# A change to a kernel

A Trainium2 kernel in raw Bass for eight cores. Each change is traced through the code before it is run; then its result is given, and at the end why.

## The inputs

From the reference program:

~~~python
D_MODEL = 2048
BATCH = 4
SEQ = 2048
DEPTH = 1
DEC_BATCH = 4
DEC_SEQ = 8192
N_MEM = 256
D_MIX = D_MODEL
EPS = 1e-6
SSD_WIDTH = D_MIX // 2
SSD_HEAD_DIM = 64
SSD_HEADS = SSD_WIDTH // SSD_HEAD_DIM
SSD_GROUPS = 2
SSD_STATE = 128
SSD_CHUNK = 128
D_CONV = 5
CONV_CH = SSD_WIDTH + 2 * SSD_GROUPS * SSD_STATE
DT_MIN = 1e-3
DT_MAX = 1e-1
ATT_WIDTH = D_MIX // 4
ATT_HEAD_DIM = 64
ATT_HEADS = ATT_WIDTH // ATT_HEAD_DIM
ATT_KV_HEADS = 2
WINDOW = 128
BLOCK = 128
MEM_WIDTH = D_MIX - SSD_WIDTH - ATT_WIDTH
MEM_HEADS = 4
MEM_HEAD_DIM = MEM_WIDTH // MEM_HEADS
IN_SIZES = (CONV_CH, SSD_WIDTH, 2 * SSD_HEADS,
            ATT_HEADS * ATT_HEAD_DIM, ATT_KV_HEADS * ATT_HEAD_DIM, ATT_KV_HEADS * ATT_HEAD_DIM, ATT_WIDTH,
            MEM_WIDTH, MEM_WIDTH)
D_IN = sum(IN_SIZES)
def setup_inputs(seed: int = 0) -> dict:
    key = jax.random.key(seed)
    ks = jax.random.split(key, 24)
    f32 = jnp.float32
    def nrm(k, shape, scale):
        return jax.random.normal(k, shape, f32) * scale
    u = jax.random.uniform(ks[8], (DEPTH, 2, SSD_HEADS), f32)
    dt0 = jnp.exp(u * (math.log(DT_MAX) - math.log(DT_MIN)) + math.log(DT_MIN))
    return {
        'x_prompt': nrm(ks[0], (BATCH, SEQ, D_MODEL), 1.0),
        'x_sample': nrm(ks[1], (DEC_BATCH, DEC_SEQ, D_MODEL), 1.0),
        'mem_prompt': nrm(ks[2], (BATCH, N_MEM, D_MODEL), 1.0),
        'mem_sample': nrm(ks[3], (DEC_BATCH, N_MEM, D_MODEL), 1.0),
        'norm_g': 1.0 + nrm(ks[4], (DEPTH, D_MODEL), 0.02),
        'w_in': nrm(ks[5], (DEPTH, D_MODEL, D_IN), D_MODEL ** -0.5),
        'conv_w': nrm(ks[6], (DEPTH, D_CONV, CONV_CH), D_CONV ** -0.5),
        'conv_b': nrm(ks[7], (DEPTH, CONV_CH), 0.02),
        'dt_bias': dt0 + jnp.log(-jnp.expm1(-dt0)),
        'a_log': jnp.log(jax.random.uniform(ks[9], (DEPTH, 2, SSD_HEADS), f32, minval=1.0, maxval=16.0)),
        'd_skip': 1.0 + nrm(ks[10], (DEPTH, SSD_HEADS), 0.02),
        'ssd_norm_g': 1.0 + nrm(ks[11], (DEPTH, SSD_WIDTH), 0.02),
        'q_norm_g': 1.0 + nrm(ks[12], (DEPTH, ATT_HEAD_DIM), 0.02),
        'k_norm_g': 1.0 + nrm(ks[13], (DEPTH, ATT_HEAD_DIM), 0.02),
        'sink': nrm(ks[14], (DEPTH, ATT_HEADS), 0.5),
        'mem_norm_g': 1.0 + nrm(ks[15], (DEPTH, D_MODEL), 0.02),
        'w_mem_kv': nrm(ks[16], (DEPTH, D_MODEL, 2 * MEM_WIDTH), D_MODEL ** -0.5),
        'mq_norm_g': 1.0 + nrm(ks[17], (DEPTH, MEM_HEAD_DIM), 0.02),
        'mk_norm_g': 1.0 + nrm(ks[18], (DEPTH, MEM_HEAD_DIM), 0.02),
        'w_out': nrm(ks[19], (DEPTH, D_MIX, D_MODEL), D_MIX ** -0.5),
    }
~~~

## The kernel

This version passes the check below. Parts that the changes do not touch are left out, as marked.

~~~python
import numpy as np
from contextlib import ExitStack
import concourse.bass as bass
import concourse.mybir as mybir
from concourse.bass_utils import run_bass_kernel_spmd
F32 = mybir.dt.float32
BF16 = mybir.dt.bfloat16
AF = mybir.ActivationFunctionType
ALU = mybir.AluOpType
AX = mybir.AxisListType
D = 2048
KC = 16
NMEM = 256
EPS = 1e-6
XF, XB, XW, XS, BT, BC, SB, REC = 0, 1024, 2048, 3072, 4096, 4352, 4864, 5888
HALF_TOK, HALF_OUT, HALF_MEM, HALVES = 0, 13, 21, 25
GROUP_HALVES = {"kv": (0,), "q": (1, 2), "mq": (3, 4)}
# ... lines 18 to 27 left out
class Sig:
# ... lines 29 to 38 left out
    def at(self, *event):
        if self.counting:
            return self.sem, self.value.get(event, 0)
        return self.sem, self.value[event]
# ... lines 43 to 63 left out
    def tensor_tensor(self, *a, **k):
        return self
    def scalar_tensor_tensor(self, *a, **k):
        return self
# ... lines 68 to 81 left out
    def wait_ge(self, *a, **k):
        return self
    def then_inc(self, *a, **k):
        return self
def build_program(segs):
# ... lines 87 to 94 left out
    xs = [din(f"x{i}", [T, D]) for i, (T, H) in enumerate(segs)]
    mems = [din(f"mem{i}", [NMEM, D]) for i in range(nseg)]
    w_feat = din("w_feat", [12, 128, KC, 128])
    w_big = din("w_big", [HALVES, 128, 4096])
    w_dt = din("w_dt", [128, KC, 32])
    g_norm = din("g_norm", [128, KC])
    g_ssd = din("g_ssd", [128, 8])
    g_mem = din("g_mem", [128, KC])
# ... lines 103 to 114 left out
    ys = [nc.dram_tensor(f"y{i}", [H, D], F32, kind="ExternalOutput").ap() for i, (T, H) in enumerate(segs)]
    wb = nc.dram_tensor("wb", [HALVES, 128, 4096], BF16, kind="Internal").ap()
    hn_st = nc.dram_tensor("hn_st", [n_own + nseg, 128, KC, 128], BF16, kind="Internal").ap()
    ck_st = nc.dram_tensor("ck_st", [n_own, 128, REC], BF16, kind="Internal").ap()
    dt_st = nc.dram_tensor("dt_st", [n_own, 128, 96], F32, kind="Internal").ap()
    with ExitStack() as es:
        def sb(name, shape, dt, stack=es):
            return stack.enter_context(nc.sbuf_tensor(name, list(shape), dt))
# ... lines 123 to 125 left out
        def sig(name, by=1):
            s = Sig(es.enter_context(nc.semaphore(name)), by)
            sigs.append(s)
            return s
        def bank(name):
            s = Bank(es.enter_context(nc.semaphore(name)))
            sigs.append(s)
# ... lines 133 to 145 left out
        with ExitStack() as sweep_a:
            cmat_f = sb("cmat_f", [128, 3, 128], F32, sweep_a)
            wf = sb("wf", [128, 12, KC, 128], BF16, sweep_a)
            hnT = sb("hnT", [128, 8, KC, 128], BF16, sweep_a)
            xin = sb("xin", [128, 2, D], F32, sweep_a)
# ... lines 151 to 158 left out
            hn = sb("hn", [128, D], BF16, sweep_a)
# ... lines 160 to 164 left out
            tot = sb("tot", [128, 4, 32], F32, sweep_a)
            dend = sb("dend", [128, 4, 32], F32, sweep_a)
            onesf = sb("onesf", [128, 128], F32, sweep_a)
            wdt_f = bg_in[:, 0, 0:512].rearrange("p (k n) -> p k n", n=32)
            wdt = sb("wdt", [128, KC, 32], BF16, sweep_a)
            gn = sb("gn", [128, KC], F32, sweep_a)
            gs = sb("gs", [128, KC], F32, sweep_a)
            gm = sb("gm", [128, KC], F32, sweep_a)
            convw = sb("convw_s", [128, 12, 5], F32, sweep_a)
# ... lines 174 to 186 stand in the diff
        E = sb("E", [128, 16, 128], BF16)
        PT = sb("PT", [128, 2, 3, 512], BF16)
        PmT = sb("PmT", [128, 2, 512], BF16)
        CBm = sb("CBm", [128, 2, 2, 128], BF16)
        yo = sb("yo", [128, 512], F32)
        yg = sb("yg", [128, 1024], F32)
        oall = sb("oall", [128, D], BF16)
        S = sb("S", [128, 1024], F32)
        Sbf = sb("Sbf", [128, 1024], BF16)
# ... lines 196 to 199 left out
        sq = sb("sq", [128, 512], F32)
# ... lines 201 to 247 left out
        p_unit = sig("p_unit")
# ... lines 249 to 285 left out
        v_y = sig("v_y")
# ... lines 287 to 319 left out
        conv_no = {k: n for n, k in enumerate(sorted(conv_at, key=lambda k: (conv_at[k], feat_no[k])))}
        convs_of = {}
        for k_ in conv_no:
            convs_of.setdefault(conv_at[k_], []).append(k_)
# ... lines 324 to 326 left out
        for si_, ti_ in AT:
            last_ = max(conv_at[si_, ti_, cb_] for cb_ in feats_of(si_, ti_) if (si_, ti_, cb_) in conv_at)
            j_ = max(last_ + 1, free_from)
            for c_ in (3, 2, 1, 0):
                chunk_no[si_, 4 * ti_ + c_] = len(chunk_no)
                chunk_steps.setdefault(j_, []).append(("tr", si_, 4 * ti_ + c_))
                if 4 * ti_ + c_:
                    chunk_steps.setdefault(j_ + 2, []).append(("st", si_, 4 * ti_ + c_))
# ... lines 335 to 339 left out
        for (si_, ch_), n_ in chunk_no.items():
            if 0 < ch_ <= own[si_]:
                d_sb_before[n_], before_ = before_, n_
# ... lines 343 to 347 left out
        for q_ in range(n_quarters):
            prep_of.setdefault(prep_slots[q_ * len(prep_slots) // n_quarters], []).append(q_)
# ... lines 350 to 354 left out
        def dtk(p):
            return AT[p]
        BTL = [(si, ti) for si in range(nseg) for ti in range(own_tiles[si])]
        CH = [(si, ch) for si in range(nseg) for ch in range(own[si])]
        ob_of = {k: n for n, k in enumerate(CH)}
        def keys_of(si, ch):
            NB = segs[si][0] // 128
            return [kb for kb in (ch - 1, ch, ch + 1) if 0 <= kb < NB]
        def kv_no(si, blk):
            return own_base[si] + si + blk
# ... lines 365 to 370 stand in the diff
            if t >= 0 and (t + 1 == len(BTL) or BTL[t + 1][0] != BTL[t][0]):
                kvs.append((BTL[t][0], own[BTL[t][0]]))
            kvs += nxt
            out += [[(("kv", 0),) + k for k in kvs[i:i + 2]] for i in range(0, len(kvs), 2)]
            out += [[(("q", 0),) + k] for k in nxt]
# ... lines 376 to 382 stand in the diff
        waiting = []
        def put_slot(units, steps):
            global_ntr = list(waiting)
            waiting.clear()
            for unit in units:
                plan_b.append(("unit", unit))
            for unit in global_ntr:
                plan_b.append(("ntr", unit))
            plan_b.extend(steps)
            for unit in units:
                if unit[0][0] in ("kv", "q", "mq", "mk"):
                    plan_b.append(("scale", unit))
                    waiting.append(unit)
        MEMB = [(si, mb) for si in range(nseg) for mb in range(2)]
# ... lines 397 to 417 stand in the diff
            put_slot(slot_, [])
        unit_no, group_no, group_key, group_last, group_first, half_no, load_no = {}, {}, [], {}, {}, {}, []
        norm_unit, ntr_no, res_no = {}, {}, {}
        for stage_ in plan_b:
            if stage_[0] == "unit":
                unit_ = stage_[1]
                unit_no[unit_] = len(unit_no)
                if not group_key or group_key[-1] != unit_[0]:
                    group_key.append(unit_[0])
                    group_first[len(group_key) - 1] = unit_
                group_no[unit_] = len(group_key) - 1
                group_last[len(group_key) - 1] = unit_
                if unit_[0][0] == "o":
                    res_no[unit_] = len(res_no)
                if unit_[0][0] in ("kv", "q", "mq", "mk"):
                    norm_unit[unit_] = len(norm_unit)
# ... lines 434 to 438 left out
        for g_, key_ in enumerate(group_key):
# ... lines 440 to 444 left out
        for ob_, (si_, ch_) in enumerate(CH):
            kbs_ = keys_of(si_, ch_)
            uses_ = [("cb",)] + [("s", 0, kb) for kb in kbs_[:2]] + [("s", 0, kb) for kb in kbs_[2:]] + [("s", 1, kb) for kb in kbs_]
            uses_ += [("seg", hq) for hq in range(4)] + [("pv", 0), ("pv", 1), ("ms", 0), ("ms", 1), ("mpv", 0), ("mpv", 1)]
            uses_ += [("y", 0), ("off", 0, 0), ("off", 0, 1), ("y", 1), ("off", 1, 0), ("off", 1, 1), ("st", 0), ("st", 1)]
            for use_ in uses_:
                acc_of[(ob_,) + use_] = turn % 4
# ... lines 452 to 485 left out
        def sp_setup(e):
# ... lines 487 to 498 left out
            for t_, d_, n_ in ((dtb_bc, dtb_d, "dtb"), (A_bc, alog_d, "alog"), (dskip_bc, dskip_d, "dskip"), (gq_bc, gq_d, "gq"),
                               (gk_bc, gk_d, "gk"), (esink, sink_d, "sink"), (gmq_bc, gmq_d, "gmq"), (gmk_bc, gmk_d, "gmk")):
                e.dma_start(out=t_[:], in_=d_.partition_broadcast(128)).then_inc(*d_const(n_))
# ... lines 502 to 518 left out
        def sp_chunk(e, kind, si, ch):
            n = chunk_no[si, ch]
            if kind == "tr" and ch < own[si]:
                ob, c, p = ob_of[si, ch], ch % 4, AT.index((si, ch // 4))
                e.wait_ge(*A[2 + conv_no[si, ch // 4, 11] % 2].at("cv", si, ch // 4, 11))
# ... lines 524 to 530 left out
            if kind == "st" and ch <= own[si]:
                e.wait_ge(*a_Sa.at(n))
                e.dma_start(out=ck_st[ob_of[si, ch - 1], :, SB:REC], in_=Sa_bf[:]).then_inc(*d_sb(n))
        def sp_sweep_a(e):
            sp_setup(e)
            for j in range(n_slots):
# ... lines 537 to 542 left out
                for step in chunk_steps.get(j - 1, []):
                    sp_chunk(e, *step)
                for q in prep_of.get(j, []):
# ... lines 546 to 548 left out
            for step in chunk_steps.get(n_slots - 1, []):
                sp_chunk(e, *step)
        def pe_norm(e, n):
            e.wait_ge(*a_hn.at(n))
            for h in range(2):
                e.wait_ge(*T[h].free_for("hn", n))
                for k in range(8 * h, 8 * h + 8):
                    ins = e.transpose(out=pv[:, k, :], in_=hn[:, k * 128:(k + 1) * 128], identity=identb)
                ins.then_inc(*p_hnT(n, h))
        def pe_feat(e, j):
# ... lines 559 to 566 left out
            s0 = p % 2 * 4
            n = 1 if halo_only(si, ti, cb) else 4
            for k in range(KC):
                ins = e.matmul(psA[j % 2][:, 0:n * 128].rearrange("p (s n) -> p s n", n=128), lhsT=wf[:, cb, k, :], rhs=hnT[:, s0:s0 + n, k, :],
                               start=k == 0, stop=k == KC - 1)
            ins.then_inc(*p_feat(j))
        def pe_conv(e, si, ti, cb):
# ... lines 574 to 579 left out
            for k in range(5):
                ins = e.matmul(psA[2 + n % 2][:], lhsT=Dw[:, cb, k, :], rhs=u[:, j % 15, k:k + 512], start=k == 0, stop=k == 4)
            ins.then_inc(*p_conv(si, ti, cb))
        def pe_dt(e, p):
# ... lines 584 to 587 left out
            for i in range(4):
                for k in range(KC):
                    ins = e.matmul(pd[:, i, :], lhsT=hnT[:, p % 2 * 4 + i, k, :], rhs=wdt[:, k, :], start=k == 0, stop=k == KC - 1)
            ins.then_inc(*p_dt(p))
        def pe_cum(e, p):
# ... lines 593 to 595 left out
            for i in range(4):
                for j, lh in enumerate((Tf_f, Tb_f, onesf[:])):
                    ins = e.matmul(pc[:, i, j, :], lhsT=lh, rhs=dq[:, p % 3, i, 0, :], start=True, stop=True)
            ins.then_inc(*p_cum(p))
        def pe_chunk_a(e, kind, si, ch):
            n, p, c = chunk_no[si, ch], AT.index((si, ch // 4)), ch % 4
            if kind == "tr":
                e.wait_ge(*A[2 + conv_no[si, ch // 4, 9] % 2].at("cv", si, ch // 4, 9))
                for h, cbs, use in ((0, range(8), "x"), (1, range(8, 10), "bt")):
                    e.wait_ge(*T[h].free_for(use, n))
                    for cb in cbs:
                        ins = e.transpose(out=psT[:, cb * 128:(cb + 1) * 128], in_=cv[:, p % 2, cb, c * 128:(c + 1) * 128], identity=identb)
                    ins.then_inc(*p_ctr(n, h))
# ... lines 609 to 615 left out
        def pe_sweep_a(e):
# ... lines 617 to 620 left out
            for j in range(n_slots):
# ... lines 622 to 624 left out
                for key in convs_of.get(j, []):
# ... lines 626 to 632 left out
                for step in chunk_steps.get(j, []):
# ... lines 634 to 695 left out
        def act_chunk_a(e, kind, si, ch):
            n = chunk_no[si, ch]
# ... lines 698 to 707 left out
            elif ch <= own[si]:
                e.wait_ge(*Y[1].at("S", n))
                if d_sb_before.get(n) is not None:
                    e.wait_ge(*d_sb.at(d_sb_before[n]))
                e.activation(out=Sa_bf[:], in_=Sa[:], func=AF.Copy).then_inc(*a_Sa(n))
        def act_sweep_a(e):
# ... lines 714 to 720 left out
            for j in range(n_slots):
# ... lines 722 to 727 left out
                for key in convs_of.get(j, []):
# ... lines 729 to 735 left out
                for step in chunk_steps.get(j, []):
# ... lines 737 to 741 left out
        def dve_wf(e, cb):
            e.wait_ge(*d_wf[cb % 2].at(cb))
            e.tensor_tensor(out=wf[:, cb], in0=wf_stage(cb), in1=bc(gn[:], [128, KC, 128], 2), op=ALU.mult).then_inc(*v_wf(cb))
        def dve_Dw(e, cb):
            for k in range(5):
                ins = e.tensor_scalar_mul(out=Dw[:, cb, k, :], in0=cmat_f[:, 0, :], scalar1=convw[:, cb, k:k + 1])
            if cb == 11:
                ins.then_inc(*v_Dw())
        def dve_dt(e, p):
# ... lines 751 to 753 left out
            e.tensor_tensor(out=dtmp[:], in0=psY[:, 512:640].rearrange("p (c n) -> p c n", n=32), in1=bc(dtb_bc[:], [128, 4, 32], 1),
                            op=ALU.add).then_inc(*Y[1]("dt", p))
# ... lines 756 to 766 left out
        def dve_dts(e, p):
            if p < len(AT):
                e.wait_ge(*a_dt.at("dtv", p))
                e.tensor_tensor(out=dq[:, p % 3, :, 0, :], in0=dq[:, p % 3, :, 3, :], in1=bc(A_bc[:], [128, 4, 32], 1), op=ALU.mult).then_inc(*v_dt("a4", p))
            if p:
                e.wait_ge(*a_dt.at("end", p - 1))
                e.tensor_tensor(out=dq[:, (p - 1) % 3, :, 4, :], in0=dq[:, (p - 1) % 3, :, 3, :], in1=dend[:], op=ALU.mult).then_inc(*v_dt("wgt", p - 1))
        def dve_bg(e, q):
# ... lines 775 to 779 left out
            e.tensor_tensor(out=bg_out[:].rearrange("p (k n) -> p k n", n=width), in0=bg_in[:, q % 2, :].rearrange("p (k n) -> p k n", n=width),
                            in1=bc(gcol, [128, k, width], 2), op=ALU.mult).then_inc(*v_bg(q))
        def dve_chunk_a(e, kind, si, ch):
            n, p, c = chunk_no[si, ch], AT.index((si, ch // 4)), ch % 4
            if kind == "tr":
# ... lines 785 to 790 left out
                def scaled(out, by):
                    return e.tensor_tensor(out=heads64(out), in0=heads64(xtok[:]), in1=bc(by, [128, 16, 64], 2), op=ALU.mult)
                if ch:
# ... lines 794 to 796 left out
                if ch < own[si]:
# ... lines 798 to 803 left out
            else:
                opening = ch == segs[si][0] // 128 - 1
# ... lines 806 to 810 left out
                if not opening:
                    e.wait_ge(*a_dt.at("end", p))
                    e.tensor_tensor(out=heads64(Sa[:]), in0=heads64(Sa[:]), in1=bc(dq[:, p % 3, c, 2, 16:32], [128, 16, 64], 2), op=ALU.mult).then_inc(*v_Sa("mul", n))
                    e.wait_ge(*v_Sa.at("mul", n))
                for g in range(2):
                    gs_ = slice(g * 512, (g + 1) * 512)
                    e.wait_ge(*p_sta.at(n, g))
                    if opening:
                        e.tensor_copy(out=Sa[:, gs_], in_=psY[:, gs_]).then_inc(*Y[g]("S", n))
                    else:
                        e.tensor_tensor(out=Sa[:, gs_], in0=Sa[:, gs_], in1=psY[:, gs_], op=ALU.add).then_inc(*Y[g]("S", n))
        def dve_sweep_a(e):
# ... lines 823 to 825 left out
            e.tensor_tensor(out=wdt[:], in0=wdt_f, in1=bc(gn[:], [128, KC, 32], 2), op=ALU.mult).then_inc(*v_par("wdt"))
# ... lines 827 to 832 left out
            e.tensor_tensor(out=gq_bc[:], in0=gq_bc[:], in1=gk_bc[:], op=ALU.mult)
            e.tensor_tensor(out=gmq_bc[:], in0=gmq_bc[:], in1=gmk_bc[:], op=ALU.mult).then_inc(*v_par("gains"))
            e.wait_ge(*v_par.at("gains"))
            for j in range(n_slots):
# ... lines 837 to 851 left out
                for step in chunk_steps.get(j, []):
                    dve_chunk_a(e, *step)
                for q in prep_of.get(j, []):
                    dve_bg(e, q)
        def pool_norm(e, n):
# ... lines 857 to 860 left out
            e.tensor_scalar(out=r, in0=ssx[:, n % 2:n % 2 + 1], scalar1=1.0 / D, scalar2=EPS, op0=ALU.mult, op1=ALU.add).then_inc(*g_rx("mean", n))
# ... lines 862 to 884 left out
            for j in range(n_slots):
                p, si, ti, cb = slot_a(j)
                if j < n_feat and p + 1 < len(AT) and cb in (0, 2, 4, 6):
                    pool_norm(e, 4 * p + 4 + cb // 2)
                if j < n_feat:
                    pool_u(e, j)
        def unit_psum(u):
            b = unit_no[u] % 2
            return Y[b], psY[:, b * 512:(b + 1) * 512]
# ... lines 894 to 900 stand in the diff
            return rec[:, m % 2, 0:4096].bitcast(F32)
        def ntr_psum(u):
            b = ntr_no[u] % 2
            return T[b], psT[:, b * 1024:b * 1024 + 512]
        def score_split(ob):
            si, ch = CH[ob]
            uses = [(g, kb) for g in range(2) for kb in keys_of(si, ch)]
            return (uses[:2], uses[2:5], uses[5:]) if len(uses) == 6 else (uses[:2], uses[2:], [])
        def opening(ob):
            return CH[ob][1] == 0
        def closing(ob):
            return CH[ob][1] == own[CH[ob][0]] - 1
        def acc(ob, *use):
            return A[acc_of[(ob,) + use]], psA[acc_of[(ob,) + use]]
        def last_reader(n):
            for si in range(nseg):
                if n <= kv_no(si, own[si]):
                    return ob_of[si, min(n - kv_no(si, 0) + 1, own[si] - 1)]
        def kv_unit(si, blk):
            return ("kv", 0), si, blk
        def head_shape(u):
            return {"kv": (2, 64), "q": (8, 64), "mq": (4, 128), "mk": (4, 128)}[u[0][0]]
        def sp_group(e, g):
            if g < len(group_key):
                for i, h in enumerate(half_no[g]):
                    if h >= 4:
                        e.wait_ge(*p_unit.at(group_last[half_group[h - 4]]))
                    e.dma_start(out=wring[:, h % 4, :], in_=wb[halves_of(group_key[g])[i]]).then_inc(*d_w[h % 4](h))
        def sp_hn_back(e, ob):
            si, blk = CH[ob]
            e.dma_start(out=hnB[:, ob % 4], in_=hn_st[kv_no(si, blk)]).then_inc(*d_hn[ob % 4](ob))
        def sp_hn_beyond(e, si):
            e.dma_start(out=hnL[:], in_=hn_st[kv_no(si, own[si])]).then_inc(*d_hn[4](si))
        def sp_rec(e, ob):
            if ob < len(CH):
# ... lines 936 to 947 left out
        def sp_sweep_b(e):
# ... lines 949 to 957 left out
            e.dma_start(out=zs[:].rearrange("p a n -> p (a n)")[:, 0:6144].bitcast(F32).rearrange("p (a n) -> p a n", n=512), in_=alibi_d).then_inc(*d_alibi())
            for m, (si, mb) in enumerate(MEMB):
# ... lines 960 to 963 left out
            for ob in range(2):
                e.wait_ge(*a_hn.at("m", len(MEMB) - 2 + ob))
                sp_rec(e, ob)
            for stage in plan_b:
                if stage[0] == "unit":
                    u = stage[1]
                    g = group_no[u]
                    if u == group_first[g] and g:
                        sp_group(e, g + 1)
# ... lines 973 to 979 stand in the diff
                        e.wait_ge(*p_unit.at(u))
                        sp_hn_beyond(e, u[1] + 1)
                if stage[0] == "s1" and stage[1]:
                    sp_rec(e, stage[1] + 1)
            for s in d_y:
                e.wait_ge(*s.all())
        def pe_unit(e, u):
            (kind, i), si, blk = u
            g = group_no[u]
# ... lines 989 to 991 left out
            if kind in ("mk", "mv"):
                src = oT[:, MEMB.index((si, blk))]
                for h in range(2):
                    e.wait_ge(*T[h].at("hn", "m", MEMB.index((si, blk))))
            elif kind == "o":
                src = oT_of(unit_ob(u))
                for h in range(2):
                    e.wait_ge(*T[h].at("o", unit_ob(u)))
# ... lines 1000 to 1002 left out
            else:
                src = hnB[:, unit_ob(u) % 4]
                e.wait_ge(*d_hn[unit_ob(u) % 4].at(unit_ob(u)))
            Yb, psum = unit_psum(u)
            e.wait_ge(*Yb.free_for("unit", u))
            halves = half_no[g]
            for k in range(KC):
                if kind == "kv":
                    ins = e.matmul(psum[:, 0:256], lhsT=src[:, k, :], rhs=wring[:, halves[0] % 4, k * 256:(k + 1) * 256], start=k == 0, stop=k == KC - 1)
                else:
                    ins = e.matmul(psum, lhsT=src[:, k, :], rhs=wring[:, halves[k // 8] % 4, k % 8 * 512:(k % 8 + 1) * 512], start=k == 0, stop=k == KC - 1)
            ins.then_inc(*p_unit(u))
        def pe_ntr(e, u):
            n = norm_unit[u]
            e.wait_ge(*(v_qn.at(n) if u[0][0] in ("kv", "mk") else unit_psum(u)[0].at("unit", u)))
            Tb, psum = ntr_psum(u)
            e.wait_ge(*Tb.free_for("ntr", u))
            for i in range(1 if u[0][0] == "kv" else 4):
                ins = e.transpose(out=psum[:, i * 128:(i + 1) * 128], in_=qn[:, n % 2, i * 128:(i + 1) * 128], identity=identb)
            ins.then_inc(*p_ntr(u))
        def pe_memory(e, m):
            e.wait_ge(*a_hn.at("m", m))
            for h in range(2):
                e.wait_ge(*T[h].free_for("hn", "m", m))
                for k in range(8 * h, 8 * h + 8):
                    ins = e.transpose(out=pv[:, k, :], in_=oall[:, k * 128:(k + 1) * 128], identity=identb)
                ins.then_inc(*p_hnT("m", m, h))
        def pe_scores(e, ob, uses):
            si, ch = CH[ob]
            for g, kb in uses:
                Ab, psum = acc(ob, "s", g, kb)
                e.wait_ge(*ntr_psum(kv_unit(si, kb))[0].at("ntr", kv_unit(si, kb)))
                e.wait_ge(*Ab.free_for("PT", ob, g, kb))
                ks = slice(g * 64, (g + 1) * 64)
                e.matmul(psum[:], lhsT=kT[ks, kv_no(si, kb) % 12, :], rhs=qT[ks, ob % 8, :], start=True, stop=False)
                e.matmul(psum[:], lhsT=identb, rhs=alibi_b[:, (kb - ch + 1) * 2 + g, :], start=False, stop=True).then_inc(*p_s(ob, g, kb))
# ... lines 1039 to 1045 left out
        def pe_pv(e, ob, g):
            si, ch = CH[ob]
            kbs = keys_of(si, ch)
# ... lines 1049 to 1051 left out
            po = psum[:, 0:260].rearrange("p (h n) -> p h n", n=65)
            for r in range(4):
                for n, kb in enumerate(kbs):
                    ins = e.matmul(po[:, r, :], lhsT=PT[:, g, kb - ch + 1, r * 128:(r + 1) * 128], rhs=vaug[:, kv_no(si, kb) % 12, g, :],
                                   start=n == 0, stop=n == len(kbs) - 1)
            ins.then_inc(*p_pv(ob, g))
        def pe_ms(e, ob, mc):
            si, ch = CH[ob]
            Ab, psum = acc(ob, "ms", mc)
            e.wait_ge(*ntr_psum((("mq", 0), si, ch))[0].at("ntr", (("mq", 0), si, ch)))
            e.wait_ge(*Ab.free_for("Pm", ob, mc))
            for h in range(4):
                ins = e.matmul(psum[:, h * 128:(h + 1) * 128], lhsT=mkT[:, si, h, mc * 128:(mc + 1) * 128], rhs=mqT[:, ob % 6, h * 128:(h + 1) * 128],
                               start=True, stop=True)
            ins.then_inc(*p_ms(ob, mc))
        def pe_mpv(e, ob, hp):
            si, ch = CH[ob]
# ... lines 1069 to 1071 left out
            po = psum[:, 0:258].rearrange("p (h n) -> p h n", n=129)
            for hh in range(2):
                for mc in range(2):
                    h = 2 * hp + hh
                    ins = e.matmul(po[:, hh, :], lhsT=PmT[:, mc, h * 128:(h + 1) * 128], rhs=mvaug[:, si, mc, h, :], start=mc == 0, stop=mc == 1)
            ins.then_inc(*p_mpv(ob, hp))
        def pe_y(e, ob, g):
# ... lines 1079 to 1083 left out
            for h in range(8 * g, 8 * g + 8):
                out = psum[:, (h - 8 * g) * 64:(h - 8 * g + 1) * 64]
                e.matmul(out, lhsT=E[:, h, :], rhs=r[:, XF + h * 64:XF + (h + 1) * 64], start=False, stop=False)
                ins = e.matmul(out, lhsT=X[:, 1, h, :], rhs=r[:, XB + h * 64:XB + (h + 1) * 64], start=False, stop=h == 8 * g + 7)
            ins.then_inc(*p_y(ob, g))
# ... lines 1089 to 1103 left out
        def pe_otr(e, ob):
            e.wait_ge(*a_o.at(ob))
            e.wait_ge(*acc(ob, "mpv", 1)[0].at("mo", ob, 1))
            for h in range(2):
                e.wait_ge(*T[h].free_for("o", ob))
                for k in range(8 * h, 8 * h + 8):
                    ins = e.transpose(out=pv[:, k, :], in_=oall[:, k * 128:(k + 1) * 128], identity=identb)
                ins.then_inc(*p_otr(ob, h))
        def pe_step(e, step, ob):
            r = rec[:, ob % 2]
            if step == "s0":
# ... lines 1115 to 1117 left out
                for g in range(2):
                    ins = e.matmul(psum[:, g * 128:(g + 1) * 128], lhsT=r[:, BC + g * 128:BC + (g + 1) * 128],
                                   rhs=r[:, BC + (2 + g) * 128:BC + (3 + g) * 128], start=True, stop=True)
                ins.then_inc(*p_cb(ob))
                q = ("q", 0), CH[ob][0], CH[ob][1]
# ... lines 1123 to 1130 left out
            elif step == "s3":
# ... lines 1132 to 1134 left out
            elif step == "s4":
# ... lines 1136 to 1138 left out
            elif step == "s5":
# ... lines 1140 to 1144 left out
            elif step == "s7":
                pe_off(e, ob, 0, 1)
                pe_y(e, ob, 1)
            elif step == "s8":
# ... lines 1149 to 1152 left out
            elif step == "otr":
                pe_otr(e, ob)
        def pe_sweep_b(e):
# ... lines 1156 to 1159 left out
            for stage in plan_b:
                if stage[0] == "unit":
# ... lines 1162 to 1164 left out
                elif stage[0] == "x0":
                    for si, mb in MEMB:
                        e.wait_ge(*ntr_psum((("mk", 0), si, mb))[0].at("ntr", (("mk", 0), si, mb)))
                        e.wait_ge(*unit_psum((("mv", 0), si, mb))[0].at("unit", (("mv", 0), si, mb)))
                elif stage[0] in STEPS:
                    pe_step(e, *stage)
        def act_memory(e, m):
# ... lines 1172 to 1176 left out
            e.activation(out=oall[:], in_=xm(m), func=AF.Square, accum_out=ssx[:, m % 2:m % 2 + 1]).then_inc(*a_sq("m", m))
            e.wait_ge(*g_rx.at("m", m))
            e.activation(out=oall[:], in_=xm(m), func=AF.Identity, scale=rstdx[:, m % 2:m % 2 + 1]).then_inc(*a_hn("m", m))
            e.wait_ge(*p_hnT.at("m", m, 1))
            e.activation(out=oT[:, m, 8:16, :], in_=pv[:, 8:16, :], func=AF.Copy).then_inc(*T[1]("hn", "m", m))
        def sq_free(e, u):
            n = sq_users.index(u)
            if n:
                before = sq_users[n - 1]
                e.wait_ge(*(v_ss.at(norm_unit[before]) if before in norm_unit else unit_psum(before)[0].at("unit", before)))
        def act_unit(e, u):
            (kind, i), si, blk = u
            Yb, psum = unit_psum(u)
            if kind == "o":
                return
            e.wait_ge(*p_unit.at(u))
            if kind == "mv":
                e.activation(out=mvaug[:, si, blk, :, 0:128], in_=psum.rearrange("p (h d) -> p h d", d=128), func=AF.Copy).then_inc(*Yb("unit", u))
            elif kind == "z":
                sq_free(e, u)
                e.activation(out=sq[:], in_=psum, func=AF.Tanh, scale=0.5).then_inc(*a_th(u))
            else:
                n = norm_unit[u]
                sq_free(e, u)
                if kind == "kv":
# ... lines 1202 to 1204 left out
                    e.activation(out=sq[:, 0:128], in_=psum[:, 0:128], func=AF.Square).then_inc(*a_usq(n))
                else:
                    e.activation(out=sq[:], in_=psum, func=AF.Square).then_inc(*a_usq(n))
        def act_scores(e, ob, uses):
            si, ch = CH[ob]
            for g, kb in uses:
                Ab, psum = acc(ob, "s", g, kb)
                e.wait_ge(*p_s.at(ob, g, kb))
                if ob:
                    e.wait_ge(*p_pv.at(ob - 1, g))
                e.activation(out=PT[:, g, kb - ch + 1, :], in_=psum[:], func=AF.Exp, scale=0.125).then_inc(*Ab("PT", ob, g, kb))
# ... lines 1216 to 1221 left out
        def act_y2(e, ob, g):
            e.wait_ge(*v_y.at("g", ob, g))
# ... lines 1224 to 1226 left out
            e.activation(out=oall[:, g * 512:(g + 1) * 512], in_=yg[:, g * 512:(g + 1) * 512], func=AF.Square, accum_out=ss2[:, g:g + 1]).then_inc(*a_y2(ob, g))
        def act_on(e, ob):
# ... lines 1229 to 1231 left out
            for g in range(2):
                gs_ = slice(g * 512, (g + 1) * 512)
                ins = e.activation(out=oall[:, gs_], in_=yg[:, gs_], func=AF.Identity, scale=rs2[:, g:g + 1])
            ins.then_inc(*a_o(ob))
        def act_step(e, step, ob):
            if step == "s0":
# ... lines 1238 to 1244 left out
            elif step == "s3":
                act_seg(e, ob, 2)
                act_seg(e, ob, 3)
            elif step == "s4":
# ... lines 1249 to 1254 left out
            elif step == "s8":
                act_y2(e, ob, 0)
            elif step == "s9":
                act_y2(e, ob, 1)
                if not closing(ob):
                    e.wait_ge(*acc(ob, "st", 1)[0].at("S", ob, 1))
                    e.wait_ge(*p_off.at(ob, 1, 0))
                    e.activation(out=Sbf[:], in_=S[:], func=AF.Copy).then_inc(*a_Sbf(ob))
            elif step == "otr":
# ... lines 1264 to 1272 stand in the diff
            for m in range(len(MEMB)):
                act_memory(e, m)
            for stage in plan_b:
                if stage[0] == "unit":
                    act_unit(e, stage[1])
                elif stage[0] == "on":
                    act_on(e, stage[1])
                elif stage[0] in STEPS:
                    if stage[0] == "s0" and stage[1]:
                        act_on(e, stage[1] - 1)
                    act_step(e, *stage)
        def dve_unit(e, u):
            (kind, i), si, blk = u
            Yb, psum = unit_psum(u)
# ... lines 1287 to 1295 stand in the diff
                e.wait_ge(*d_res[n % 4].at(n))
                e.tensor_tensor(out=res[:, n % 4, :], in0=psum, in1=res[:, n % 4, :], op=ALU.add).then_inc(*Yb("unit", u))
            elif kind != "mv":
                n = norm_unit[u]
                nh, hd = head_shape(u)
                e.wait_ge(*a_usq.at(n))
                if n >= 2:
                    e.wait_ge(*g_rs.at("mean", n - 2))
                e.tensor_reduce(out=ssn[:, n % 2, 0:nh], in_=sq[:, 0:nh * hd].rearrange("p (h d) -> p h d", d=hd), axis=AX.X, op=ALU.add).then_inc(*v_ss(n))
        def dve_scale(e, u):
# ... lines 1306 to 1308 left out
            Yb, psum = unit_psum(u)
# ... lines 1310 to 1315 left out
            if kind in ("q", "mq"):
                e.tensor_tensor(out=out, in0=p3, in1=by, op=ALU.mult).then_inc(*Yb("unit", u))
                return
            mid, gain = (kt, gq_bc) if kind == "kv" else (yo, gmq_bc)
# ... lines 1320 to 1322 left out
            e.tensor_tensor(out=m3, in0=p3, in1=by, op=ALU.mult).then_inc(*Yb("unit", u))
            e.wait_ge(*Yb.at("unit", u))
            e.tensor_tensor(out=out, in0=m3, in1=bc(gain[:], [128, nh, hd], 1), op=ALU.mult).then_inc(*v_qn(n))
        def dve_ntr(e, u):
# ... lines 1327 to 1331 left out
            elif kind == "kv":
# ... lines 1333 to 1336 left out
            else:
                ob = unit_ob(u)
# ... lines 1339 to 1342 left out
        def dve_X(e, ob, d, half):
            if ob >= len(CH):
# ... lines 1345 to 1349 left out
            e.tensor_tensor(out=X[:, d, h0:h0 + 8, :], in0=bc(recf(ob)[:, d * 16 + h0:d * 16 + h0 + 8], [128, 8, 128], 2),
                            in1=bc((Tf_b, Tb_b)[d], [128, 8, 128], 1), op=ALU.mult).then_inc(*v_X(ob, d, half))
        def dve_M(e, ob, hq):
# ... lines 1353 to 1355 left out
            e.tensor_tensor(out=X[:, 1, hs, :], in0=E[:, hs, :], in1=bc(CBm[:, 1, hq // 2, :], [128, 4, 128], 1), op=ALU.mult).then_inc(*v_M("b", ob, hq))
            e.wait_ge(*v_M.at("b", ob, hq))
            e.tensor_tensor(out=E[:, hs, :], in0=E[:, hs, :], in1=bc(CBm[:, 0, hq // 2, :], [128, 4, 128], 1), op=ALU.mult).then_inc(*v_M(ob, hq))
        def dve_pv(e, ob, g):
            Ab, psum = acc(ob, "pv", g)
            po = psum[:, 0:260].rearrange("p (h n) -> p h n", n=65)
            dn = den[:, g]
            e.wait_ge(*p_pv.at(ob, g))
            e.tensor_tensor(out=dn, in0=po[:, :, 64], in1=esink[:, 4 * g:4 * g + 4], op=ALU.add).then_inc(*v_den("sum", ob, g))
            e.wait_ge(*v_den.at("sum", ob, g))
            e.reciprocal(out=dn, in_=dn).then_inc(*v_den("rec", ob, g))
            e.wait_ge(*v_den.at("rec", ob, g))
            if ob:
# ... lines 1369 to 1375 stand in the diff
            Ab, psum = acc(ob, "mpv", hp)
            po = psum[:, 0:258].rearrange("p (h n) -> p h n", n=129)
            dn = den[:, 2 + hp]
            e.wait_ge(*p_mpv.at(ob, hp))
            e.reciprocal(out=dn[:, 0:2], in_=po[:, :, 128]).then_inc(*v_den("m", ob, hp))
# ... lines 1381 to 1387 stand in the diff
            Ab, psum = acc(ob, "off", g, d)
            e.wait_ge(*p_off.at(ob, g, d))
            if d == 0 and (g or ob):
                e.wait_ge(*(v_y.at("g", ob, 0) if g else v_y.at("g", ob - 1, 1)))
            by = recf(ob)[:, 32 + 16 * d + 8 * g:32 + 16 * d + 8 * g + 8]
            out = psum if d else yo
            done = v_y("off", ob, g) if d else Ab("off", ob, g, d)
            e.tensor_tensor(out=heads64(out[:]), in0=heads64(psum[:]), in1=bc(by, [128, 8, 64], 2), op=ALU.mult).then_inc(*done)
        def dve_y(e, ob, g):
            Ab, psum = acc(ob, "y", g)
            e.wait_ge(*p_y.at(ob, g))
            e.wait_ge(*acc(ob, "off", g, 0)[0].at("off", ob, g, 0))
            e.tensor_tensor(out=yo[:], in0=yo[:], in1=psum[:], op=ALU.add).then_inc(*Ab("y", ob, g))
        def dve_gate(e, ob, g):
            gs_ = slice(g * 512, (g + 1) * 512)
            e.wait_ge(*acc(ob, "y", g)[0].at("y", ob, g))
            Ab, psum = acc(ob, "off", g, 1)
            e.wait_ge(*v_y.at("off", ob, g))
            e.tensor_tensor(out=yo[:], in0=yo[:], in1=psum[:], op=ALU.add).then_inc(*Ab("off", ob, g, 1))
# ... lines 1407 to 1413 stand in the diff
                cbp = psum[:, 0:256].rearrange("p (g n) -> p g n", n=128)
                if opening(ob):
                    if ob:
                        e.wait_ge(*p_off.at(ob - 1, 1, 0))
                    e.memset(Sbf[:], 0.0).then_inc(*v_S("zero", ob))
                e.wait_ge(*p_cb.at(ob))
                if ob:
                    e.wait_ge(*v_M.at(ob - 1, 3))
                e.tensor_tensor(out=CBm[:, 0, :, :], in0=cbp, in1=bc(Tf_b, [128, 2, 128], 1), op=ALU.mult)
                e.tensor_tensor(out=CBm[:, 1, :, :], in0=cbp, in1=bc(Tb_b, [128, 2, 128], 1), op=ALU.mult).then_inc(*Ab("CB", ob))
# ... lines 1424 to 1426 left out
            elif step == "s3":
# ... lines 1428 to 1430 left out
            elif step == "s4":
                dve_pv(e, ob, 1)
                dve_X(e, ob + 1, 0, 0)
            elif step == "s5":
# ... lines 1435 to 1437 left out
            elif step == "s6":
                dve_off(e, ob, 0, 0)
                dve_y(e, ob, 0)
                if not opening(ob):
                    e.wait_ge(*a_Sbf.at(ob - 1))
                    e.tensor_tensor(out=heads64(S[:]), in0=heads64(S[:]), in1=bc(recf(ob)[:, 64:80], [128, 16, 64], 2), op=ALU.mult).then_inc(*v_S("mul", ob))
            elif step == "s7":
# ... lines 1445 to 1447 left out
            elif step == "s8":
# ... lines 1449 to 1452 left out
            elif step == "s9":
# ... lines 1454 to 1457 left out
                for g in range(2):
                    Ab, psum = acc(ob, "st", g)
                    gs_ = slice(g * 512, (g + 1) * 512)
                    e.wait_ge(*p_st.at(ob, g))
                    if opening(ob):
                        e.tensor_copy(out=S[:, gs_], in_=psum[:]).then_inc(*Ab("S", ob, g))
                    else:
                        e.tensor_tensor(out=S[:, gs_], in0=S[:, gs_], in1=psum[:], op=ALU.add).then_inc(*Ab("S", ob, g))
                dve_X(e, ob + 1, 1, 1)
        def dve_sweep_b(e):
            wait_sweep_a(e)
            e.wait_ge(*d_alibi.at())
            e.tensor_copy(out=alibi_b[:], in_=zs[:].rearrange("p a n -> p (a n)")[:, 0:6144].bitcast(F32).rearrange("p (a n) -> p a n", n=512)).then_inc(*v_par("alibi"))
            for m in range(len(MEMB)):
                e.wait_ge(*p_hnT.at("m", m, 0))
                e.tensor_copy(out=oT[:, m, 0:8, :], in_=pv[:, 0:8, :]).then_inc(*T[0]("hn", "m", m))
            e.wait_ge(*v_par.at("alibi"))
            for stage in plan_b:
                if stage[0] == "unit":
# ... lines 1477 to 1481 left out
                elif stage[0] == "x0":
# ... lines 1483 to 1485 left out
                elif stage[0] in STEPS:
                    dve_step(e, *stage)
        def pool_memory(e, m):
# ... lines 1489 to 1492 left out
            e.tensor_scalar(out=r, in0=ssx[:, m % 2:m % 2 + 1], scalar1=1.0 / D, scalar2=EPS, op0=ALU.mult, op1=ALU.add).then_inc(*g_rx("m mean", m))
            e.wait_ge(*g_rx.at("m mean", m))
            e.tensor_tensor(out=r, in0=r, in1=mhalf[:, 0:1], op=ALU.pow).then_inc(*g_rx("m", m))
        def pool_unit(e, u):
            (kind, i), si, blk = u
            if kind == "o":
                n = res_no[u]
                e.wait_ge(*unit_psum(u)[0].at("unit", u))
                e.dma_start(out=ys[si][blk * 128:(blk + 1) * 128, i * 512:(i + 1) * 512], in_=res[:, n % 4, :]).then_inc(*d_y[n % 4](n))
            elif u in norm_unit:
# ... lines 1503 to 1506 left out
                if n >= 2:
                    before = norm_unit_of[n - 2]
                    e.wait_ge(*unit_psum(before)[0].at("unit", before))
                e.tensor_scalar(out=r, in0=ssn[:, n % 2, 0:nh], scalar1=1.0 / hd, scalar2=EPS, op0=ALU.mult, op1=ALU.add).then_inc(*g_rs("mean", n))
                e.wait_ge(*g_rs.at("mean", n))
                e.tensor_tensor(out=r, in0=r, in1=mhalf[:, 0:nh], op=ALU.pow).then_inc(*g_rs(n))
        def pool_sweep_b(e):
# ... lines 1514 to 1518 left out
            for stage in plan_b:
                if stage[0] == "unit":
                    pool_unit(e, stage[1])
                elif stage[0] == "s9":
# ... lines 1523 to 1526 left out
                    e.tensor_scalar(out=rs2[:], in0=ss2[:], scalar1=1.0 / 512, scalar2=4 * EPS, op0=ALU.mult, op1=ALU.add).then_inc(*g_y("mean", ob))
# ... lines 1528 to 1556 left out
def _consts():
# ... lines 1558 to 1565 left out
    s_ = i[:, None]
    t_ = i[None, :]
    for o in range(3):
        dist = np.abs(t_ - s_ - 128 * (o - 1)).astype(np.float32)
# ... lines 1570 to 1576 left out
def _rows(W):
    return W.reshape(KC, 128, W.shape[1]).transpose(1, 0, 2)
# ... lines 1579 to 1581 left out
def _core_params(p, rev):
    w_in = p["w_in"]
    xbc, zssd, dtc, q, k, v, zatt, mq, zmem = np.split(w_in, np.cumsum([1536, 1024, 32, 512, 128, 128, 512, 512])[:], axis=1)
# ... lines 1585 to 1593 left out
    q = q.reshape(D, 2, 4, 64).transpose(0, 2, 1, 3).reshape(D, 512)
    kv = np.ascontiguousarray(_rows(np.concatenate([k, v], axis=1))).reshape(128, 4096)
    big = [kv] + _halves(np.concatenate([q, mq, zssd, zatt, zmem], axis=1)) + _halves(p["w_out"]) + _halves(p["w_mem_kv"])
    cmat, al = _consts()
    f = np.float32
    out = {
        "w_feat": np.ascontiguousarray(_rows(xbc).reshape(128, KC, 12, 128).transpose(2, 0, 1, 3)),
        "w_big": np.stack(big),
        "w_dt": np.ascontiguousarray(np.concatenate([dt_f, dt_b], 1).reshape(KC, 128, 32).transpose(1, 0, 2)),
        "g_norm": np.ascontiguousarray(p["norm_g"].reshape(KC, 128).T),
        "g_ssd": np.ascontiguousarray(p["ssd_norm_g"].reshape(8, 128).T),
        "g_mem": np.ascontiguousarray(p["mem_norm_g"].reshape(KC, 128).T),
# ... lines 1606 to 1621 left out
def run_layer(seq_groups, params, n_pairs):
# ... lines 1623 to 1627 left out
    for c in range(2 * n_pairs):
        kk, par = c // 2, c % 2
        m = dict(cp[par])
        for i, (x, mem) in enumerate(seq_groups):
# ... lines 1632 to 1634 left out
        in_maps.append(m)
    res = run_bass_kernel_spmd(nc, in_maps, core_ids=list(range(2 * n_pairs)))
    outs = []
    for i, (x, mem) in enumerate(seq_groups):
        T = x.shape[1]
        H = T // 2
        y = np.empty((n_pairs, T, D), np.float32)
# ... lines 1642 to 1648 left out
        outs.append(y)
# ... lines 1650 to 1654 left out
~~~

## The check

Each version is built for the chip and then run in the instruction-level simulator with its race detector on. The run must end, and the outputs must be finite and agree with the reference within bounds. A version can fail by a data race, a semaphore race, a deadlock, NaN or inf, wrong values, a read of memory that it has not written, or a refusal by the build. The simulator fills memory that was never written with NaN and refuses most reads of bytes that still belong to an earlier tile. The race detector takes semaphore waits and drains, with what follows from them, as order. Queue order serves between TensorE's matmuls and transposes, except in the row-tile case below; on another engine it does not order a compute instruction's write after an earlier compute instruction's read, whatever the distance. It also counts as data races, when nothing orders them, two engines on one PSUM bank and 32-partition quadrant, reads included; two matmuls from different row tiles of one tiling mode into one bank and quadrant; and two Pool instructions in which different Q7 cores both read or both write the same 16 partitions, the cores being counted from each operand's start partition. A wait on an engine's compute instruction covers its earlier compute instructions. Most reads of SBUF or PSUM bytes last written under another tensor's name are refused, padding included.

## Change 1, to the kernel above

~~~diff
--- before.py
+++ after.py
@@ -174,13 +174,13 @@
             convb = sb("convb_s", [128, 12], F32, sweep_a)
         wring = sb("wring", [128, 4, 4096], BF16)
         hnB = sb("hnB", [128, 4, KC, 128], BF16)
-        zs = sb("zs", [128, 6, D], BF16)
+        zs = sb("zs", [128, 5, D], BF16)
         hnL = sb("hnL", [128, KC, 128], BF16)
         qT = sb("qT", [128, 8, 512], BF16)
         mqT = sb("mqT", [128, 6, 512], BF16)
         kT = sb("kT", [128, 12, 128], BF16)
         vaug = sb("vaug", [128, 12, 2, 65], BF16)
-        oT = sb("oT", [128, 5, KC, 128], BF16)
+        oT = sb("oT", [128, 6, KC, 128], BF16)
         rec = sb("rec", [128, 2, REC], BF16)
         dts = sb("dts", [128, 2, 96], F32)
         X = sb("X", [128, 2, 16, 128], BF16)
@@ -365,6 +365,7 @@
         def blocks_b(t):
             si, ti = BTL[t]
             return [(si, 4 * ti + i) for i in range(4)]
+        Z_ORDER = (2, 3, 0, 1)
         def dense_of(t):
             kvs, out = [], []
             nxt = blocks_b(t + 1) if t + 1 < len(BTL) else []
@@ -376,7 +377,7 @@
             if t >= 1:
                 out += [[(("o", i),) + k] for i in range(4) for k in blocks_b(t - 1)]
             out += [[(("mq", 0),) + k] for k in nxt]
-            out += [[(("z", i),) + k] for i in range(4) for k in nxt]
+            out += [[(("z", i),) + k] for i in Z_ORDER for k in nxt]
             return out
         STEPS = ("s0", "s1", "otr", "s2", "s3", "s4", "s5", "s6", "s7", "s8", "s9")
         plan_b = []
@@ -397,21 +398,29 @@
         for kind_ in ("mk", "mv"):
             for si_, mb_ in MEMB:
                 put_slot([((kind_, 0), si_, mb_)], [])
-        for slot_ in dense_of(-1):
-            put_slot(slot_, [])
-        put_slot([], [])
-        plan_b.append(("x0",))
-        for t_ in range(len(BTL)):
-            slots_ = dense_of(t_)
-            keys_ = blocks_b(t_)
-            for c_ in range(4):
-                ob_ = ob_of[keys_[c_]]
-                mine_ = slots_[len(slots_) * c_ // 4:len(slots_) * (c_ + 1) // 4]
-                steps_ = [(s_, ob_ - 1 if s_ == "otr" else ob_) for s_ in STEPS if s_ != "otr" or ob_]
-                if not mine_:
-                    put_slot([], steps_)
-                for i_, units_ in enumerate(mine_):
-                    put_slot(units_, steps_[len(steps_) * i_ // len(mine_):len(steps_) * (i_ + 1) // len(mine_)])
+        dense_ = [slot_ for t_ in range(-1, len(BTL)) for slot_ in dense_of(t_)]
+        slot_of = {unit_: n_ for n_, slot_ in enumerate(dense_) for unit_ in slot_}
+        def earliest(step, ob):
+            si, ch = CH[ob]
+            if step == "s0":
+                return max([slot_of[("q", 0), si, ch]] + [slot_of[("kv", 0), si, kb] for kb in keys_of(si, ch)]) + 1
+            if step == "s4":
+                return max(slot_of[("mq", 0), si, ch] + 1, slot_of[("z", 2), si, ch])
+            gate = {"s3": 2, "s5": 3, "s7": 0, "s8": 1}.get(step)
+            return 0 if gate is None else slot_of[("z", gate), si, ch]
+        opens_ = slot_of[("z", Z_ORDER[1]), CH[0][0], CH[0][1]] - 3
+        steps_at = {}
+        soonest_ = 0
+        for ob_ in range(len(CH)):
+            steps_ = [(s_, ob_ - 1 if s_ == "otr" else ob_) for s_ in STEPS if s_ != "otr" or ob_]
+            for i_, step_ in enumerate(steps_):
+                even_ = opens_ + (ob_ * len(steps_) + i_) * (len(dense_) - opens_) // (len(CH) * len(steps_))
+                soonest_ = max(soonest_, even_, earliest(*step_))
+                steps_at.setdefault(min(soonest_, len(dense_) - 1), []).append(step_)
+        for n_, slot_ in enumerate(dense_):
+            if n_ == opens_:
+                plan_b.append(("x0",))
+            put_slot(slot_, steps_at.get(n_, []))
         put_slot([], [])
         plan_b += [("on", len(CH) - 1), ("otr", len(CH) - 1)]
         for slot_ in [[(("o", i),) + k] for i in range(4) for k in blocks_b(len(BTL) - 1)]:
@@ -894,7 +903,7 @@
         def unit_ob(u):
             return ob_of[u[1], u[2]]
         def oT_of(ob):
-            return hnB[:, ob % 4] if ob >= len(CH) - 4 else oT[:, ob % 5]
+            return hnB[:, ob % 4] if ob >= len(CH) - 4 else oT[:, ob % 6]
         def recf(ob):
             return dts[:, ob % 2, :]
         def xm(m):
@@ -973,7 +982,7 @@
                     for n, key in res_of.items():
                         if unit_no[key] == unit_no[u] + 2:
                             sp_res(e, n)
-                    if u[0] == ("z", 3) and unit_ob(u) + 4 < len(CH):
+                    if u[0] == ("z", Z_ORDER[-1]) and unit_ob(u) + 4 < len(CH):
                         e.wait_ge(*p_unit.at(u))
                         sp_hn_back(e, unit_ob(u) + 4)
                     if u[0][0] == "kv" and u[2] == own[u[1]] and u[1] + 1 < nseg:
@@ -1264,9 +1273,9 @@
                 for h in range(2):
                     e.wait_ge(*p_otr.at(ob, h))
                     if ob >= len(CH) - 4:
-                        e.wait_ge(*p_unit.at((("z", 3),) + CH[ob]))
-                    elif ob >= 5:
-                        e.wait_ge(*p_unit.at((("o", 3),) + CH[ob - 5]))
+                        e.wait_ge(*p_unit.at((("z", Z_ORDER[-1]),) + CH[ob]))
+                    elif ob >= 6:
+                        e.wait_ge(*p_unit.at((("o", 3),) + CH[ob - 6]))
                     e.activation(out=oT_of(ob)[:, 8 * h:8 * h + 8, :], in_=pv[:, 8 * h:8 * h + 8, :], func=AF.Copy).then_inc(*T[h]("o", ob))
         def act_sweep_b(e):
             wait_sweep_a(e)
@@ -1287,9 +1296,9 @@
             if kind == "z":
                 ob = unit_ob(u)
                 e.wait_ge(*a_th.at(u))
-                if ob >= 6:
-                    e.wait_ge(*v_y.at("g", ob - 6, 1))
-                e.scalar_tensor_tensor(out=zs[:, ob % 6, i * 512:(i + 1) * 512], in0=sq[:], scalar=1.0, in1=psum, op0=ALU.add, op1=ALU.mult).then_inc(*Yb("unit", u))
+                if ob >= 5:
+                    e.wait_ge(*v_y.at("g", ob - 5, 1))
+                e.scalar_tensor_tensor(out=zs[:, ob % 5, i * 512:(i + 1) * 512], in0=sq[:], scalar=1.0, in1=psum, op0=ALU.add, op1=ALU.mult).then_inc(*Yb("unit", u))
             elif kind == "o":
                 n = res_no[u]
                 e.wait_ge(*p_unit.at(u))
@@ -1369,7 +1378,7 @@
                 e.wait_ge(*p_otr.at(ob - 1, 1))
             for r in range(4):
                 c0 = 1024 + (4 * g + r) * 64
-                ins = e.scalar_tensor_tensor(out=oall[:, c0:c0 + 64], in0=po[:, r, 0:64], scalar=dn[:, r:r + 1], in1=zs[:, ob % 6, c0:c0 + 64],
+                ins = e.scalar_tensor_tensor(out=oall[:, c0:c0 + 64], in0=po[:, r, 0:64], scalar=dn[:, r:r + 1], in1=zs[:, ob % 5, c0:c0 + 64],
                                              op0=ALU.mult, op1=ALU.mult)
             ins.then_inc(*Ab("o", ob, g))
         def dve_mpv(e, ob, hp):
@@ -1381,7 +1390,7 @@
             e.wait_ge(*v_den.at("m", ob, hp))
             for hh in range(2):
                 c0 = 1536 + (2 * hp + hh) * 128
-                ins = e.scalar_tensor_tensor(out=oall[:, c0:c0 + 128], in0=po[:, hh, 0:128], scalar=dn[:, hh:hh + 1], in1=zs[:, ob % 6, c0:c0 + 128],
+                ins = e.scalar_tensor_tensor(out=oall[:, c0:c0 + 128], in0=po[:, hh, 0:128], scalar=dn[:, hh:hh + 1], in1=zs[:, ob % 5, c0:c0 + 128],
                                              op0=ALU.mult, op1=ALU.mult)
             ins.then_inc(*Ab("mo", ob, hp))
         def dve_off(e, ob, g, d):
@@ -1407,7 +1416,7 @@
             e.wait_ge(*Ab.at("off", ob, g, 1))
             if ob:
                 e.wait_ge(*a_o.at(ob - 1))
-            e.tensor_tensor(out=yg[:, gs_], in0=yo[:], in1=zs[:, ob % 6, gs_], op=ALU.mult).then_inc(*v_y("g", ob, g))
+            e.tensor_tensor(out=yg[:, gs_], in0=yo[:], in1=zs[:, ob % 5, gs_], op=ALU.mult).then_inc(*v_y("g", ob, g))
         def dve_step(e, step, ob):
             if step == "s0":
                 Ab, psum = acc(ob, "cb")
~~~

### Trace

1. Hunks in order.
 - `zs` goes from 6 to 5 rows and `oT` from 5 to 6 slots.
 - `Z_ORDER = (2, 3, 0, 1)` is added, and the z units follow it.
 - The plan builder is replaced: one list `dense_`, with steps spread by `even_`, `earliest`, `soonest_` and `opens_`.
 - `oT_of` takes `% 6`.
 - The `hnB` reload is triggered by `Z_ORDER[-1]`.
 - The "otr" copy on ScalarE waits on `("z", Z_ORDER[-1])` or on `("o", 3)` of `ob - 6`.
 - The z write takes `% 5` and waits on `v_y` "g" of `ob - 5`.
 - Three readers of `zs` take `% 5`.

2. Space and aliasing. `zs` loses 2048 x 2 = 4096 bytes per partition and `oT` gains 16 x 128 x 2 = 4096, so the sum is unchanged. The alibi staging uses elements 0:6144 of `zs`, and 5 x 2048 = 10240 holds them. `act_memory` and `dve_sweep_b` write `oT[:, m]` with m up to 3, inside 6.

3. Dense slots by hand. The inputs give T = 2048 and 8192 and H = T // 2, so there are 8 + 32 = 40 blocks and 10 tiles. Blocks are numbered by `ob`, and the slots are counted with the short segment first.
 - t = -1: 2 kv + 4 q + 4 mq + 16 z = 26 slots, 0..25.
 - t = 0: 26 slots, 26..51.
 - With the short segment first, t = 1 ends the first segment, so it has 3 kv slots and also 16 o slots: 43 slots, 52..94.
 - In that order t = 2..8 have 42 slots each, starting at 95, 137, 179, 221, 263, 305, 347.
 - t = 9: 1 kv + 16 o, slots 389..405.
 
 The total is 406. `opens_` is the slot of z3 of block 0, which is 14, minus 3, so 11. For `ob >= 1`, `even_ = 11 + (11*ob + i) * 395 // 440`.

4. Is a z read before it is written? `put_slot` places the units before the steps, and `dve_unit` writes `zs` in the unit stage. The reads at 1024.. are z2, at 1536.. z3, and those of the gates z0 and z1. The table {"s3": 2, "s5": 3, "s7": 0, "s8": 1} makes each step no earlier than its z, and `soonest_` is cumulative. For ob 36, s3 has `even_` 369 and z2 at 373, so it moves to 373. Which step holds `dve_mpv` is left out. Nothing printed contradicts the table.

5. Can the z write wait on something later on its own queue? z2 of ob 7 sits in slot 39 and needs `v_y.at("g", 2, 1)`. Step s8 of ob 2 is index 31: 31 x 395 // 440 = 27, slot 38. If `dve_gate(ob, 1)` is in s8, that is one slot earlier. In s9 it would be index 32, slot 39, after the unit. The VectorE lines of s8 and s9 are left out. ScalarE runs `act_y2(e, ob, 1)` in s9 and `act_y2(e, ob, 0)` in s8, and the builder gates s8 on z1, which both point to s8. Later tiles have more room: with the short segment first z2 of ob 11 is in slot 82, and s8 of ob 6 is 11 + 75 x 395 // 440 = 78. This margin is thin but is no finding.

6. `hnB` reload. z1 is now the last reader of a block, and `if u[0] == ("z", Z_ORDER[-1])` waits `p_unit.at(u)` before `sp_hn_back`. The kv, q, mq and earlier z units of that block precede z1 on the TensorE queue, and matmuls complete in program order, as the Trainium skill states in "TensorE: Matmul & The Clock Gate". The late `oT_of` in `hnB` waits on the same z1. That closes.

7. Is `oT` written before its o unit? The otr of ob 3 is in the steps of ob 4, index 46: slot 11 + 41 = 52. The o0 unit of ob 3 is in slot 62 with the short segment first. At the end, the otr of ob 35 is index 398: slot 11 + 357 = 368, and o0 of ob 35 is in slot 393. That order holds.

8. Is an `oT` slot free when otr wants it? ScalarE runs `e.wait_ge(*p_unit.at((("o", 3),) + CH[ob - 6]))` inside "otr". The old plan tied steps to their tile. The new one spreads them at 9.875 slots per block, so four blocks take 39.5 slots where a tile takes 42. The steps therefore gain 2.5 slots per tile on the o units.
 - ob 6 waits for o3 of ob 0: that is slot 52 + 3 + 4 + 12 = 71. The otr is index 79, slot 81. Good.
 - ob 22 waits for o3 of ob 16: slot 221 + 6 + 12 = 239. The otr is index 255, slot 239, after the units. Just in time.
 - ob 26 waits for o3 of ob 20: slot 263 + 18 = 281. The otr is index 299, slot 279.
 - ob 30 waits for o3 of ob 24: slot 305 + 18 = 323. The otr is index 343: 343 x 395 // 440 = 307, slot 318.
 - ob 34 waits for o3 of ob 28: slot 365. The otr is index 387, slot 358.
 
 `earliest` has no entry for "otr", and no z, q or kv gate delays these. The z units of tile 7 end at slot 304, for example.

9. Does a forward wait resolve itself? TensorE may run ahead while ScalarE stands still. For ob 26, only s2 of ob 27 (slot 280) lies between. The score banks reused that early are those ScalarE released in s0 and s1, so this one probably resolves.

10. For ob 30, ScalarE stops in slot 318. It has not reached s2 or s3 of ob 31, which it takes in order after otr. TensorE must run s2 (319), s3 (320), s4 (321) and s5 (322) of ob 31 before `pe_unit` of o3 for ob 24 in slot 323.
 - The banks turn modulo 4 in the order of `uses_`: cb 0, scores 1, 2, 3, 0, 1, 2, seg 3, 0, 1, 2, pv 3, 0, ms 1, 2.
 - seg 3 takes the bank of the sixth score. `score_split` puts that score alone in its third part, and the exp that empties it is on ScalarE.
 - `pe_pv(ob, 1)` needs that exp in `PT`, and ms 0 takes the bank of seg 2. ScalarE reads seg 2 in `act_seg(e, ob, 2)`, under its own s3.
 - VectorE consumes pv 1 in s4 by `dve_pv(e, ob, 1)`.

 The TensorE lines of s3 to s5 are left out. With pv 1 consumed in s4 and ms gated at s4, however, TensorE needs ScalarE's s2 and s3 before slot 323. ScalarE waits for TensorE's o3, and TensorE waits for ScalarE. Neither queue can pass the other.

11. Could another segment order avoid it? With the long segment first, t = 7 starts at 304 with 3 kv slots, and o3 of ob 24 is again in slot 323. The otr stays at 318. ob 34 is worse, 7 slots ahead.

12. Forecast. Space, z gating and the `hnB` order hold as far as printed. The fault met first is the wait for o3 of `ob - 6`, which the even spread places before the unit it names, at ob 30 with five slots between. It does not depend on timing, because every queue follows the plan. A hang is expected. The residual doubt is the unprinted TensorE steps.

Verdict before the run: it deadlocks (chance of passing: 8 in 100).

### Result

The version deadlocked.

~~~text
DeadlockException: Deadlock detected!
simulate(): machine quiescent with 5 timeline(s) still parked — deadlock:
  Core 0: ACT waits for PE, PE waits for ACT.
  Core 0: ACT is stuck at I-33617 (EventSemaphore, just before kernel.py:1279): p_unit (Sem162) is 347 and must be >= 350. PE I-25120 (Matmult, kernel.py:1022) would add 1, but comes 35 instructions after I-25085, where PE is stuck; 102 more instructions would add to it.
  Core 0: PE is stuck at I-25085 (EventSemaphore, just before kernel.py:1053): A3_empty (Sem103) is 304 and must be >= 305. ACT I-33624 (Activation, kernel.py:1224) would add 1, but comes 7 instructions after I-33617, where ACT is stuck; 54 more instructions would add to it.
  Core 0: DVE is stuck at I-41464 (EventSemaphore, just before kernel.py:1365): A0_empty (Sem100) is 307 and must be >= 308. ACT I-33627 (Activation, kernel.py:1230) would add 1, but comes 10 instructions after I-33617, where ACT is stuck; 53 more instructions would add to it.
  Core 0: SP is stuck at I-1942 (EventSemaphore, just before kernel.py:956): d_y1 (Sem151) is 416 and must be >= 432. PL I-44802 (DMACopy, kernel.py:1510) would add 16, but comes 1 instruction after I-44801, where PL is stuck; 13 more instructions would add to it.
  Core 0: PL is stuck at I-44801 (EventSemaphore, just before kernel.py:1510): Y0_empty (Sem106) is 251 and must be >= 252. DVE I-41476 (TensorTensor, kernel.py:1306) would add 1, but comes 12 instructions after I-41464, where DVE is stuck; 51 more instructions would add to it.
~~~

## Trying a fix

Step 10 found this. `p_unit` at 350 is o3 of block 24: 329 units precede its tile's dense slots in either segment order, then 8 or 9 kv and q units and 12 o units. ACT holds there in "otr" of block 30. PE's missing `A3_empty` increment is ACT's exp, 7 instructions past that wait. A repair must keep "otr" from preceding the unit it names, so `earliest` needs that entry.

~~~diff
--- before.py
+++ after.py
@@ -407,4 +407,8 @@
             if step == "s4":
                 return max(slot_of[("mq", 0), si, ch] + 1, slot_of[("z", 2), si, ch])
+            if step == "otr":
+                if ob >= len(CH) - 4:
+                    return slot_of[("z", Z_ORDER[-1]), si, ch]
+                return slot_of[((("o", 3),) + CH[ob - 6])] if ob >= 6 else 0
             gate = {"s3": 2, "s5": 3, "s7": 0, "s8": 1}.get(step)
             return 0 if gate is None else slot_of[("z", gate), si, ch]
~~~

Units precede steps in a slot, so every "otr" now follows its o3 or z1. Blocks 26, 30 and 34 move from slots 279, 318 and 358 to about 280, 323 and 365, and following steps bunch until the even spread catches up. The next z writes needing late steps start near slot 373, well after them. Space is unchanged. The risk is a later fault, in the unprinted steps or the last tile, that this hang hid. Chance of passing: 85 in 100.

The patched version passed the check.

The run confirms that the gate removes the hang; the patched version was not run on a chip. It cures the fault: only placement changes, all waits stay. It gives up the even spread, bunching steps in slots 280, 323 and 365; cutting `even_` per tile was another place. The `z` branch moves nothing. "329 units precede its tile's dense slots in either segment order" is false: with the long segment first it is 328, before 9 units.

## Why change 1 failed

A queue runs in plan order, so a step that waits for a unit must not be planned so far ahead that the unit's own queue first needs something behind that wait. In the passing kernel the steps were cut with each tile's own slots, so o3 came first. A chip would hang too: the Trainium skill lists unsatisfiable semaphore waits as a cause in "Debugging Trainium Hangs", and gives ScalarE a strict FIFO in "PSUM — Partial Sum Buffer".

The trace in hindsight. The trace's forecast was right, for the right cause. Step 10 decided it, and its slots recount correctly.

Step 4 is false in one number: "s3 has `even_` 369". Index 400 gives 400 x 395 // 440 = 359, plus 11, so 370; the move to 373 stands.

Step 9 guessed that block 26's wait "probably resolves"; the run settles this, since it reached block 30. Step 5 leaned on left-out VectorE lines; the hang came elsewhere, and the patched version keeps that distance and passes. Step 10 rested on left-out TensorE lines for s3 to s5; the unit count in the message puts the stop already in slot 320.

To carry over. When a change spreads steps over a plan by a ratio, compute for each forward wait both the slot of the waiting step and the slot of the unit it names, out to the late blocks where the drift has accumulated. Where the plan does not otherwise bound that lead, a planner gate should name the wait, as "otr" shows. The try's sentence that a repair must keep "otr" from preceding the unit it names is stricter than the rule: block 26's "otr" stood ahead of its unit and resolved.
